# A change to a kernel

A Trainium2 kernel in raw Bass. Each change is traced through the code before it is run; then its result is given, and at the end why.

## The inputs

From the reference program:

~~~python
D_MODEL = 1024
BATCH = 1
SEQ = 2048
DEPTH = 1
N_MIXERS = 4
EPS = 1e-6
Q_BLOCK = 128
CHUNK = 64
ML_HEADS = 8
ML_DV = D_MODEL // ML_HEADS
ML_DQK = D_MODEL // (2 * ML_HEADS)
SB_HEADS = 16
SB_DH = D_MODEL // SB_HEADS
FX_HEADS = 16
FX_DH = D_MODEL // FX_HEADS
GLA_HEADS = 4
GLA_DK = D_MODEL // (2 * GLA_HEADS)
GLA_DV = D_MODEL // GLA_HEADS
GLA_RANK = 16
GLA_TAU = 16.0
D_FF = ((8 * D_MODEL + 3 * 256 - 1) // (3 * 256)) * 256
ML_IN = 2 * ML_HEADS * ML_DQK + 2 * ML_HEADS * ML_DV + 2 * ML_HEADS
SB_IN = 3 * SB_HEADS * SB_DH
FX_IN = 4 * FX_HEADS * FX_DH + FX_HEADS
GLA_IN = 2 * GLA_HEADS * GLA_DK + 2 * GLA_HEADS * GLA_DV + GLA_RANK
kernel_name = 'hybrid_mlstm_stickbreak_fox_gla_trunk'
_drawn_inputs = setup_inputs
def setup_inputs(seed: int = 0) -> dict:
    key = jax.random.key(seed)
    keys = jax.random.split(key, 26)
    f32 = jnp.float32
    def nrm(i, shape, scale):
        return jax.random.normal(keys[i], shape, f32) * scale
    n_ml = len(range(0, DEPTH, N_MIXERS))
    n_sb = len(range(1, DEPTH, N_MIXERS))
    n_fx = len(range(2, DEPTH, N_MIXERS))
    n_gla = len(range(3, DEPTH, N_MIXERS))
    d = D_MODEL
    ml_b_if = jnp.concatenate([
        jnp.broadcast_to(nrm(10, (n_ml, ML_HEADS), 0.1), (n_ml, ML_HEADS)),
        jnp.linspace(3.0, 6.0, ML_HEADS, dtype=f32)[None, :] + nrm(11, (n_ml, ML_HEADS), 0.1)], axis=-1)
    return {
        'x': nrm(0, (BATCH, SEQ, d), 1.0),
        'mix_norm_g': 1.0 + nrm(1, (DEPTH, d), 0.05),
        'ffn_norm_g': 1.0 + nrm(2, (DEPTH, d), 0.05),
        'ffn_w_gate': nrm(3, (DEPTH, d, D_FF), d ** -0.5),
        'ffn_w_up': nrm(4, (DEPTH, d, D_FF), d ** -0.5),
        'ffn_w_down': nrm(5, (DEPTH, D_FF, d), D_FF ** -0.5),
        'ml_w_in': nrm(6, (n_ml, d, ML_IN), d ** -0.5),
        'ml_b_if': ml_b_if,
        'ml_norm_g': 1.0 + nrm(7, (n_ml, ML_HEADS * ML_DV), 0.05),
        'ml_w_out': nrm(8, (n_ml, ML_HEADS * ML_DV, d), (ML_HEADS * ML_DV) ** -0.5),
        'sb_w_in': nrm(9, (n_sb, d, SB_IN), d ** -0.5),
        'sb_w_out': nrm(12, (n_sb, SB_HEADS * SB_DH, d), (SB_HEADS * SB_DH) ** -0.5),
        'fx_w_in': nrm(13, (n_fx, d, FX_IN), d ** -0.5),
        'fx_b_f': jnp.linspace(2.0, 5.0, FX_HEADS, dtype=f32)[None, :] + nrm(14, (n_fx, FX_HEADS), 0.1),
        'fx_q_norm_g': 1.0 + nrm(15, (n_fx, FX_DH), 0.05),
        'fx_k_norm_g': 1.0 + nrm(16, (n_fx, FX_DH), 0.05),
        'fx_w_out': nrm(17, (n_fx, FX_HEADS * FX_DH, d), (FX_HEADS * FX_DH) ** -0.5),
        'gla_w_in': nrm(18, (n_gla, d, GLA_IN), d ** -0.5),
        'gla_w_gate_up': nrm(19, (n_gla, GLA_RANK, GLA_HEADS * GLA_DK), GLA_RANK ** -0.5),
        'gla_b_gate': nrm(20, (n_gla, GLA_HEADS * GLA_DK), 0.1),
        'gla_norm_g': 1.0 + nrm(21, (n_gla, GLA_HEADS * GLA_DV), 0.05),
        'gla_w_out': nrm(22, (n_gla, GLA_HEADS * GLA_DV, d), (GLA_HEADS * GLA_DV) ** -0.5),
    }
def setup_inputs(seed=0):
    import zlib
    import numpy as np
    out = dict(_drawn_inputs(seed))
    spreads = {}
    factors = {}
    for name, (base, spread) in spreads.items():
        noise = np.random.default_rng([zlib.crc32(name.encode()), seed]).standard_normal(out[name].shape)
        drawn = base * np.exp(spread * noise) if base else spread * noise
        out[name] = jnp.asarray(drawn.astype(out[name].dtype))
    for name, factor in factors.items():
        out[name] = (out[name] * factor).astype(out[name].dtype)
    return out
~~~

## The kernel

This version passes the check below. Parts that the changes do not touch are left out, as marked.

~~~python
from contextlib import ExitStack
import concourse.bass as bass
from concourse import mybir
F32 = mybir.dt.float32
F32R = mybir.dt.float32r
BF16 = mybir.dt.bfloat16
ALU = mybir.AluOpType
ACT = mybir.ActivationFunctionType
AX_X = mybir.AxisListType.X
P = 128
D = 1024
SEQ = 2048
# ... lines 13 to 17 left out
KD = D // P
HALVES = 2
TOK = SEQ // HALVES
TILES = TOK // P
# ... lines 22 to 24 left out
BLOCKS = 24
GROUPS = FF // (2 * P)
# ... lines 27 to 31 left out
PG = BLOCKS // 2
PU = 7 * PG
# ... lines 34 to 57 left out
def down_load_of(kind, n):
    return next(i for i, (k, a, b, _) in enumerate(DOWN_LOADS) if k == kind and a <= n < b)
# ... lines 60 to 65 stand in the diff
def act_at(h, g, i):
    n = (2 * i - 1 + g if i < 3 else 2 + 2 * g + i) if g < 2 else 4 * g + i
    return h * 4 * PG + n
def dve_at(h, g, i):
    n = (g + 1 if i == 1 else 2 * g + i + 1) if g < 2 else 3 * g + i
    return h * 3 * PG + n
def sum_at(h, g, i):
    n = (2 * g + i if i < 3 else 2 * i - 1 + g) if g < 2 else 4 * g + i
    return h * 4 * PG + n
# ... lines 75 to 80 left out
def mlstm_layer(nc, x, mix_norm_g, ffn_norm_g, w_gate, w_up, w_down, w_in, b_if, norm_g, w_out, out):
# ... lines 82 to 88 left out
    with ExitStack() as ctx:
        def sem(name):
            return ctx.enter_context(nc.semaphore(name))
# ... lines 92 to 106 left out
        r_v = region(TILES * HEADS * VW * 4)
# ... lines 108 to 111 left out
        u_hi = place("u_hi", r_u, [P, TBS, KD, NB], F32R)
        u_lo = place("u_lo", r_u + 32 * KB, [P, TBS, KD, NB], F32R)
# ... lines 114 to 117 left out
        x_in = [place(f"x_in{i}", at, [P, D], F32) for i, at in enumerate(x_at)]
        gain1 = place("gain1", r_q + 12 * KB, [P, D], F32)
        t_rows0 = [place(f"t_rows0_{i}", r_u + (16 + 2 * i) * KB, [P, NB], F32) for i in range(3)]
        raw_first = place("raw_first", r_c + 24 * KB, [P, KD, 2 * P], F32)
        pring_at = [r_a + 12 * KB, r_q + 8 * KB, r_b + 8 * KB, r_q, r_q + 4 * KB, r_q + 12 * KB]
        pring = [place(f"pring{i}", at, [P, 2, NB], F32R) for i, at in enumerate(pring_at)]
        raw = [place(f"raw{s}", at, [P, KD, 2 * P], F32) for s, at in enumerate((r_b, r_v + 16 * KB))]
        pkept = [[place(f"pkept{s}_{i}", r_q + at * KB, [P, NB], F32) for i, at in enumerate(ats)]
# ... lines 126 to 147 left out
        res = place("res", r_v, [P, TILES, D], F32)
        gain2 = place("gain2", r_a + 8 * KB, [P, D], F32)
        xn2 = [place(f"xn2_{s}", r_a + 4 * KB * s, [P, D], F32) for s in range(2)]
        raw_f = [[place(f"raw_f{f}{s}", (r_b if f == 0 else r_q + 24 * KB) + 4 * KB * s, [P, KD, P], F32)
                  for s in range(2)] for f in range(2)]
        ring_at = [r_b + 8 * KB, r_b + 12 * KB, r_a + 12 * KB, r_q, r_q + 4 * KB, r_q + 8 * KB, r_q + 12 * KB]
        ring = [place(f"ring{i}", at, [P, 2, NB], F32R) for i, at in enumerate(ring_at)]
        kept_at = [[r_v + (16 + 2 * i) * KB for i in range(7)],
                   [r_q + (16 + 2 * i) * KB for i in range(4)] + [r_a + 2 * KB * i for i in range(3)]]
        kept = [[place(f"kept{b}_{i}", at, [P, NB], F32) for i, at in enumerate(kept_at[b])] for b in range(2)]
        g_in = [place(f"g_in{i}", r_b + 2 * KB * i, [P, NB], F32) for i in range(4)]
        def blocks(name, *runs):
            ats = [at + 2 * KB * i for at, n in runs for i in range(n)]
            return [place(f"{name}_{n}", at, [P, NB], F32) for n, at in enumerate(ats)]
# ... lines 162 to 166 left out
        colt = small("colt", [P, TILES, 72])
# ... lines 168 to 172 left out
        if_raw = small("if_raw", [P, KD, 2 * HEADS])
# ... lines 174 to 176 left out
        m_prev = small("m_prev", [HEADS, TILES])
        nm_end = small("nm_end", [HEADS, TILES])
# ... lines 179 to 186 left out
        t2_first = [t_rows0[1]] + [place(f"t2_first{i}", r_u + at * KB, [P, NB], F32) for i, at in
                                   enumerate((22, 48, 50))]
# ... lines 189 to 192 left out
        proj_hbm = nc.dram_tensor("proj_hbm", [HALVES, 3, TILES, P, 8, P], F32, kind="Internal").ap()
        def banks(b, n=1):
            return ps[:, b:b + n, :].rearrange("p b n -> p (b n)")
        EPS_SET, IDENT_SET, PICK_SET, CONST_SET = 1, 3, 6, 12
# ... lines 197 to 201 left out
        qkc_loaded = [sem(f"qkc_loaded{s}") for s in range(2)]
        og_loaded = [sem(f"og_loaded{s}") for s in range(2)]
        vtc_loaded = sem("vtc_loaded")
        wo_loaded = [sem(f"wo_loaded{s}") for s in range(2)]
        raw_f_loaded = [[sem(f"raw_f_loaded{f}{s}") for s in range(2)] for f in range(2)]
# ... lines 207 to 212 stand in the diff
        bias_loaded = sem("bias_loaded")
        out_stored = sem("out_stored")
        last_stored = sem("last_stored")
        const_pool = sem("const_pool")
        const_dve = sem("const_dve")
# ... lines 218 to 238 left out
        p_fed = sem("p_fed")
        p_act = sem("p_act")
        p_dve = sem("p_dve")
        o_step = sem("o_step")
        o_gated = sem("o_gated")
# ... lines 244 to 246 left out
        colt_kept = sem("colt_kept")
# ... lines 248 to 250 left out
        dmat_done = sem("dmat_done")
# ... lines 252 to 257 left out
        num_kept = sem("num_kept")
# ... lines 259 to 266 left out
        v_kept = sem("v_kept")
# ... lines 268 to 326 left out
        def unit_read(stage, n):
            b = unit_bank(stage, n)
            part = "A" if n < 4 else part_of(stage, n)
            if part == "A":
                return banks(b, 2).rearrange("p (k t) -> p k t", k=KD)
# ... lines 332 to 350 left out
        def t_rows(stage, p):
# ... lines 352 to 354 left out
            early = rows_of(stage, p)
# ... lines 356 to 364 stand in the diff
            return slice(c * P, c * P + P)
# ... lines 366 to 375 left out
        def _(sp):
# ... lines 377 to 380 left out
            def load_x(h, i):
                slot, _ = x_slot(h, i)
                sp.dma_start(x_in[slot][:, :], x_rows[h * TILES + i]).then_inc(x_loaded[slot], 16)
# ... lines 384 to 391 left out
            def store_last(h):
                for a, i in enumerate(range(4, TILES)):
                    sp.wait_ge(added, past(h * 16 + 12 + a + 1))
                    sp.dma_start(out_rows[h * TILES + i, :, 0:NB], res[:, i, 0:NB]).then_inc(last_stored, 16)
            for h in range(HALVES):
# ... lines 397 to 416 left out
                for g in range(2, PG):
                    sp.wait_ge(p_lo_done, h * PU + unit_at(g - 2, 6) + 1)
                    load_raw(g)
                def load_qkc(c):
# ... lines 421 to 424 left out
                    sp.dma_start(qkc[c % 2][:, :, :], proj_hbm[h, 0, c]).then_inc(qkc_loaded[c % 2], 16)
# ... lines 426 to 433 left out
                def load_wo(jj, s):
                    if jj:
                        sp.wait_ge(wolo_done, h * 16 + 4 * s + 4)
                    sp.dma_start(wo_raw[s][:, :, :], w_out_k[:, 4 * s:4 * s + 4, NB * jj:NB * jj + NB])\
# ... lines 438 to 445 stand in the diff
                load_qkc(0)
                sp.wait_ge(p_fed, h * PU + unit_at(11, 3) + 1)
                load_wo(0, 1)
# ... lines 449 to 456 stand in the diff
                load_og(1)
                load_wo(1, 0)
                sp.wait_ge(colt_turned, h + 1)
# ... lines 460 to 465 stand in the diff
                    load_og(c)
# ... lines 467 to 488 left out
                for i, (_, _, _, after) in enumerate(DOWN_LOADS):
                    if i in LOAD_AT:
                        continue
# ... lines 492 to 524 left out
        def _(pool):
            nc.gpsimd.memset(eps[:, :], EPS).then_inc(const_pool, 1)
            nc.gpsimd.memset(ident[:, :], 0.0).then_inc(const_pool, 1)
            pool.wait_ge(const_pool, 2)
            nc.gpsimd.affine_select(out=ident[:, :], in_=ident[:, :], compare_op=ALU.not_equal, fill=1.0, base=0,
                                    pattern=[[-1, P]], channel_multiplier=1).then_inc(const_pool, 1)
            nc.gpsimd.memset(pick_src[:, :, :], 0.0).then_inc(const_pool, 1)
            for row in (0, 32):
                pool.wait_ge(const_pool, 4 + (1 if row else 0))
                nc.gpsimd.affine_select(out=pick_src[:, :, :], in_=pick_src[:, :, :], compare_op=ALU.not_equal,
                                        fill=1.0, base=-row, pattern=[[-1, HEADS], [0, P]], channel_multiplier=1)\
                    .then_inc(const_pool, 1)
            nc.gpsimd.memset(mask[:, :, :], 0.0).then_inc(const_pool, 1)
            nc.gpsimd.memset(not_first[:, :], 1.0).then_inc(const_pool, 1)
            nc.gpsimd.memset(m_end[:, :], 0.0).then_inc(const_pool, 1)
            nc.gpsimd.memset(state[:, :, :], 0.0).then_inc(const_pool, 1)
            pool.wait_ge(const_pool, 10)
            nc.gpsimd.affine_select(out=mask[:, :, :], in_=mask[:, :, :], compare_op=ALU.is_ge, fill=MASKED, base=0,
                                    pattern=[[0, 4], [1, P]], channel_multiplier=-1).then_inc(const_pool, 1)
            nc.gpsimd.memset(not_first[:, :].rearrange("p (c t) -> p c t", t=P)[:, :, 0:1], 0.0)\
                .then_inc(const_pool, 1)
# ... lines 546 to 555 left out
            for h in range(HALVES):
# ... lines 557 to 575 left out
                def store_block(g, k):
                    kind, j = g // 4, 2 * (g % 4) + (1 if k >= 2 else 0)
                    t = 1 if k in (1, 2) else 0
# ... lines 579 to 585 stand in the diff
                        pool.wait_ge(o_gated, done + 1)
                        store_block(g, 0)
                        pool.wait_ge(o_gated, done + 2)
                        store_block(g, 2)
# ... lines 590 to 599 stand in the diff
                        pool.wait_ge(p_dve, dve_at(h, g, 2))
                        store_block(g, 2)
                        pool.wait_ge(p_dve, dve_at(h, g, 3))
                        store_block(g, 1)
                        pool.wait_ge(p_act, act_at(h, g, 4))
                        store_block(g, 3)
                def load_res(q):
                    pool.sem_inc(pool_passed, 1)
# ... lines 608 to 614 stand in the diff
                    pool.wait_ge(res_added, out_at(h, i, 1))
                    pool.sem_inc(pool_passed, 1)
                    pool.dma_start(h_hbm[h * TILES + i], res[:, i, :]).then_inc(h_stored[i], 16)
                for c in range(TILES):
                    if c >= 3:
                        store_h(c - 3)
                    if c < 4:
                        pool.wait_ge(num_kept, h * 16 + c * 2 + 2)
# ... lines 623 to 641 left out
                for q in range(4):
                    pool.wait_ge(drained, past(h * NE + 3 * q))
                    pool.sem_inc(pool_passed, 1)
                    pool.dma_start(res[:, 2 * q:2 * q + 2, :],
                                   h_hbm[bass.ds(h * TILES + 2 * q, 2)].rearrange("t p d -> p t d"))\
                        .then_inc(res_loaded[q], 16)
                def store_out(first, half, after, rows=2):
                    cols_ = slice(half * NB, half * NB + NB)
                    for a, i in enumerate(range(first, first + 4, rows)):
                        pool.wait_ge(added, past(h * 16 + after + a + 1))
                        pool.sem_inc(pool_passed, 1)
                        pool.dma_start(out_rows[bass.ds(h * TILES + i, rows), :, cols_].rearrange("t p d -> p t d"),
# ... lines 654 to 660 left out
        def _(act):
# ... lines 662 to 669 left out
            def norm1_sum(h, i):
                slot, count = x_slot(h, i)
                act.wait_ge(x_loaded[slot], count)
                n = 2 * h * TILES + i
# ... lines 674 to 679 left out
            def proj_hi(h, n):
                g, q = unit_of(n)
                if g < 2 and q < 2:
                    act.wait_ge(first_loaded[g], h * 16 + 16)
                elif q in (0, 1, 6):
# ... lines 685 to 687 left out
                if n >= PRING:
                    act.wait_ge(p_fed, h * PU + n - PRING + 1)
# ... lines 690 to 694 left out
            act.wait_ge(const_pool, EPS_SET)
            for h in range(HALVES):
# ... lines 697 to 702 left out
                def gate_part(t, step):
                    g, a = (2 * h + t) * 14, (2 * h + t) * 7
                    now = slice(t * NB, t * NB + NB)
                    if step == 0:
# ... lines 707 to 710 left out
                    if step == 1:
# ... lines 712 to 715 left out
                    if step == 2:
                        act.wait_ge(gate_dve, g + 12)
                        nc.scalar.activation(t2[:, :], t2[:, :], ACT.Exp).then_inc(gate_act, 1)
                        nc.scalar.activation(cols[32:32 + HEADS, now], t0[:, :], ACT.Exp).then_inc(gate_act, 1)
                        act.wait_ge(gate_act, a + 5)
# ... lines 721 to 727 stand in the diff
                    if q in (0, 2, 3, 6):
                        act.wait_ge(p_fed, h * PU + unit_at(g, q) + 1)
                    if q == 0:
                        set_free(g)
                        nc.scalar.copy(k[0][:, :], banks(x_bank)).then_inc(p_act, 1)
                    if q == 2:
                        nc.scalar.copy(k[1][:, :], banks(x_bank)).then_inc(p_act, 1)
                    if q == 3:
                        nc.scalar.copy(k[2][:, :], banks(v_bank)).then_inc(p_act, 1)
                    if q == 6 and g in O_GROUPS:
                        nc.scalar.activation(k[3][:, :], banks(x_bank), ACT.Exp, scale=-1.0).then_inc(p_act, 1)
                    elif q == 6:
                        nc.scalar.copy(k[3][:, :], banks(x_bank)).then_inc(p_act, 1)
# ... lines 741 to 767 left out
                else:
# ... lines 769 to 775 left out
                    act.wait_ge(p_lo_done, h * PU + 4)
# ... lines 777 to 788 left out
                act.wait_ge(xn_done, st * TILES + TILES)
# ... lines 790 to 797 left out
                proj_hi(h, 7)
                gate_part(0, 0)
# ... lines 800 to 809 stand in the diff
                        act.wait_ge(o_step, step + 2)
                    else:
                        act.wait_ge(p_act, act_at(h, g, 4))
                        nc.scalar.activation(tile, tile, ACT.Ln, bias=1.0).then_inc(o_step, 1)
                        act.wait_ge(o_step, step + 1)
                    nc.scalar.activation(tile, tile, ACT.Exp, scale=-1.0).then_inc(o_gated, 1)
                def split_out(jj, k):
                    s = k // 4
                    if k % 4 == 0:
                        act.wait_ge(wo_loaded[s], h * 32 + 16 * (jj + 1))
                    nc.scalar.activation(wo[jj][0][:, k, :], wo_raw[s][:, k % 4, :], ACT.Copy,
# ... lines 821 to 828 stand in the diff
                                   .rearrange("p (k t) -> p k t", k=HEADS)).then_inc(v_kept, 1)
                def decay_matrix(c):
                    act.wait_ge(darg_done, h * 8 + c + 1)
                    for i in range(HEADS):
                        nc.scalar.activation(dmat[:, i, :], ps[:, spread_bank(c) + i // 4, (i % 4) * P:(i % 4) * P + P],
# ... lines 834 to 844 stand in the diff
                        keep_unit(g, q)
                    if n + PRING < PU:
                        proj_hi(h, n + PRING)
                    if g == PG - 1:
                        if q == 2:
                            split_out(0, 0)
                            split_out(0, 1)
# ... lines 852 to 865 stand in the diff
                        gate_part(1, 0)
                    for t in range(2):
                        for step in (1, 2):
                            if n == GATE_ACT[step] + GATE_NEXT * t:
                                gate_part(t, step)
# ... lines 871 to 875 left out
                def keep_num(c):
# ... lines 877 to 879 left out
                    nc.scalar.copy(num[:, :, :].rearrange("p (g a) n -> p a g n", a=2)[:, :, 0:3, :],
                                   ps[:, 6:8, 0:3 * VW].rearrange("p a (g n) -> p a g n", g=3)).then_inc(num_kept, 1)
                    act.wait_ge(state_done, h * 32 + c * 4 + 4)
                    nc.scalar.copy(num[:, 6:8, :], ps[:, 2:4, 2 * VW:3 * VW]).then_inc(num_kept, 1)
                def squares(c):
                    act.wait_ge(num_kept, h * 16 + c * 2 + 2)
                    if c:
                        act.wait_ge(h_turned, h * 8 + c)
# ... lines 888 to 893 stand in the diff
                def norm2_sum(i):
                    n = (st + 1) * TILES + i
# ... lines 896 to 899 left out
                for c in range(TILES):
                    if c > 1:
                        decay_matrix(c)
                    if c:
                        hg_high(c - 1)
                    if c == 1:
                        act.wait_ge(p_fed, h * PU + PU)
                    if c == 2:
                        split_out(1, 4)
                        split_out(1, 5)
# ... lines 910 to 913 left out
                    if c + 1 < TILES:
                        keep_v(c + 1)
# ... lines 916 to 921 stand in the diff
                    s, slot = q % 2, q % RING
                    if q < 4:
                        act.wait_ge(raw_f_loaded[0][s], h * (16 * GROUPS) + n * 16 + 16)
                    elif q >= 12:
# ... lines 926 to 1037 left out
        def _(dve):
# ... lines 1039 to 1061 left out
            def sum_early(stage, p):
                early, late = rows_of(stage, p), rows_of(stage, 4 + p)
                t1r, t2r, _ = t_rows(stage, p)
                dve.wait_ge(xn_done, stage * TILES + 4 + p + 1)
# ... lines 1066 to 1074 left out
            def proj_lo(h, n):
                g, q = unit_of(n)
                dve.wait_ge(p_hi_done, h * PU + n + 1)
# ... lines 1078 to 1083 left out
            def proj_sums(h, g, step):
                w = raw[g % 2]
                lower, upper, first, second = slice(0, 4), slice(4, 8), slice(0, P), slice(P, 2 * P)
                if step == 0:
# ... lines 1088 to 1090 left out
                    if g >= 2:
                        dve.wait_ge(p_lo_done, h * PU + unit_at(g, 0) + 1)
# ... lines 1093 to 1095 left out
                if step == 1:
                    if g >= 2:
                        dve.wait_ge(p_lo_done, h * PU + unit_at(g, 1) + 1)
# ... lines 1099 to 1101 left out
                if step == 2:
                    dve.wait_ge(p_lo_done, h * PU + unit_at(g, 3) + 1)
# ... lines 1104 to 1120 left out
            dve.wait_ge(const_pool, PICK_SET)
            nc.vector.tensor_copy(pick[:, :, :], pick_src[:, :, :]).then_inc(const_dve, 1)
            nc.vector.tensor_copy(ident_b[:, :], ident[:, :]).then_inc(const_dve, 1)
            for h in range(HALVES):
# ... lines 1125 to 1134 left out
                def gate_part(t, step):
# ... lines 1136 to 1138 left out
                    if step == 0:
                        dve.wait_ge(bias_loaded, 48)
                        dve.wait_ge(const_pool, CONST_SET)
# ... lines 1142 to 1197 left out
                def add_unit(g, q):
                    k = pkept[g % 2]
                    x_bank, v_bank = 2 * (g % 3), 2 * (g % 3) + 1
                    kept_, bank, after = {1: (0, v_bank, 1), 4: (2, x_bank, 3), 5: (1, v_bank, 2)}[q]
                    dve.wait_ge(p_fed, h * PU + unit_at(g, q) + 1)
                    dve.wait_ge(p_act, act_at(h, g, after))
                    nc.vector.tensor_tensor(k[kept_][:, :], banks(bank), k[kept_][:, :], ALU.add).then_inc(p_dve, 1)
                if h == 0:
# ... lines 1206 to 1226 left out
                    add_unit(0, 1)
# ... lines 1228 to 1230 left out
                    add_unit(1, 1)
# ... lines 1232 to 1238 left out
                else:
# ... lines 1240 to 1247 left out
                    add_unit(0, 1)
# ... lines 1249 to 1251 left out
                    add_unit(1, 1)
# ... lines 1253 to 1271 left out
                def split_out(jj, k):
                    dve.wait_ge(wohi_done, h * 16 + 8 * jj + k + 1)
                    nc.vector.scalar_tensor_tensor(out=wo[jj][1][:, k, :], in0=wo_raw[k // 4][:, k % 4, :],
                                                   scalar=head_g[:, k:k + 1], in1=wo[jj][0][:, k, :].bitcast(F32),
# ... lines 1276 to 1282 stand in the diff
                        g, q = unit_of(n + PRING)
                        if q == 0:
# ... lines 1285 to 1291 left out
                    for t in range(2):
                        for step in range(2, 10):
                            if n == GATE_DVE[step] + GATE_NEXT * t:
                                gate_part(t, step)
                    if n == unit_at(PG - 1, 3):
                        split_out(0, 0)
                        split_out(0, 1)
                    if n == unit_at(PG - 1, 4):
                        split_out(0, 2)
                        split_out(0, 3)
                    if n == COLT_AT + 2:
                        dve.wait_ge(colt_turned, h + 1)
                        nc.vector.tensor_copy(colt[:, :, :],
                                              ps[:, 6:8, :].rearrange("p b (c n) -> p (b c) n", n=P)[:, :, 0:72])\
                            .then_inc(colt_kept, 1)
                def weigh(c):
# ... lines 1308 to 1310 left out
                    dve.wait_ge(qkc_loaded[c % 2], h * 64 + 16 * (c // 2) + 16)
# ... lines 1312 to 1317 left out
                def weigh_scores(c):
                    dve.wait_ge(s_done, h * 8 + c + 1)
                    dve.wait_ge(dmat_done, h * 64 + c * 8 + 8)
# ... lines 1321 to 1323 left out
                def gate_heads(c):
                    dve.wait_ge(h_turned, h * 8 + c + 1)
                    dve.wait_ge(og_loaded[c % 2], h * 64 + 16 * (c // 2) + 16)
                    nc.vector.tensor_tensor(og[c % 2][:, :, :], banks(4, 2).rearrange("p (k t) -> p k t", k=KD),
# ... lines 1328 to 1338 left out
                def head_scale_a(c):
                    p0 = h * 88 + c * 11
                    dve.wait_ge(num_kept, h * 16 + c * 2 + 2)
# ... lines 1342 to 1378 left out
                def norm2_rows(i):
# ... lines 1380 to 1384 left out
                    norm_rows((st + 1) * TILES + i, res[:, i, :], gain2[:, :], rows_of(st + 1, i)[:, :] if i >= 6
                              else res[:, i, :])
                for c in range(TILES):
                    weigh(c)
                    weigh_scores(c)
                    if c == 0:
                        for k in range(4, 8):
                            split_out(0, k)
# ... lines 1393 to 1397 left out
                        hg_low(c - 1)
# ... lines 1399 to 1404 stand in the diff
                        add_out(c - 1, 0)
                    if c in (1, 2):
                        for k in range(4 * c - 4, 4 * c):
                            split_out(1, k)
# ... lines 1409 to 1506 left out
                def feed_added(n, q, b):
                    x0, v0 = (2, 0) if b == 0 else (4, 6)
                    k = kept[b]
                    act_at = h * (10 * GROUPS) + n * 10
# ... lines 1511 to 1513 left out
                    def into(out_, bank, after):
                        dve.wait_ge(kept_act, act_at + after)
                        nc.vector.tensor_tensor(k[out_][:, :], banks(bank), k[out_][:, :], ALU.add).then_inc(kept_dve, 1)
                    def times(up, gate, after_act, after):
                        dve.wait_ge(kept_act, act_at + after_act)
# ... lines 1519 to 1541 left out
                    if q == 13:
                        dve.wait_ge(kept_act, act_at + 10)
# ... lines 1544 to 1573 left out
        def _(pe):
# ... lines 1575 to 1585 left out
            def turn_unit(stage, n):
# ... lines 1587 to 1596 left out
                if n < 4:
                    pe.wait_ge(xn_done, stage * TILES + n + 1)
# ... lines 1599 to 1628 left out
            pe.wait_ge(const_pool, IDENT_SET)
            for h in range(HALVES):
                st = 2 * h
                def project(n, k0=0, k1=4):
                    g, q = unit_of(n)
                    kind = FEED[q]
                    bank = 2 * (g % 3) + (0 if kind in ON_X else 1)
                    if k0 == 0:
                        pe.wait_ge(p_lo_done, h * PU + n + 1)
                    if kind == "P1" and g >= 3:
                        pe.wait_ge(p_act, act_at(h, g - 3, 4))
                    if kind == "P2" and g >= 3:
                        pe.wait_ge(p_dve, dve_at(h, g - 3, 3))
                    if kind == "P6":
                        pe.wait_ge(p_act, act_at(h, g, 1))
                    if kind == "P5":
                        pe.wait_ge(p_dve, dve_at(h, g, 1))
                    if kind == "P7":
                        pe.wait_ge(p_act, act_at(h, g, 2))
                    if kind == "P3":
                        pe.wait_ge(p_act, act_at(h, g, 3))
                    if kind == "P4":
                        pe.wait_ge(p_dve, dve_at(h, g, 2))
                    fresh = kind in ("P1", "P2", "P5")
                    w = pring[n % PRING]
                    for k in range(k0, k1):
                        now = slice(k * P, k * P + P)
                        pe.matmul(banks(bank), w[:, 0, now], moved(kind, 1, k), start=(fresh and k == 0), stop=False,
                                  skip_group_check=True)
                        pe.matmul(banks(bank), w[:, 0, now], moved(kind, 0, k), start=False, stop=False,
                                  skip_group_check=True)
                        last = pe.matmul(banks(bank), w[:, 1, now], moved(kind, 0, k), start=False, stop=(k == 3),
                                         skip_group_check=True)
                    if k1 == 4:
                        last.then_inc(p_fed, 1)
                def gates(t, first=0, last_=24):
                    pe.wait_ge(if_lo_done, h + 1)
                    steps = []
                    for k in range(KD):
# ... lines 1668 to 1670 left out
                    for i, (k, m) in list(enumerate(steps))[first:last_]:
# ... lines 1672 to 1681 left out
                project(0, 0, 2)
# ... lines 1683 to 1685 left out
                project(0, 2, 4)
# ... lines 1687 to 1689 left out
                project(1, 0, 2)
                if h:
                    turn_unit(st, 6)
                project(1, 2, 4)
                project(2, 0, 2)
                if h == 0:
                    turn_unit(st, 6)
                project(2, 2, 4)
                if h:
                    turn_unit(st, 7)
                project(3, 0, 2)
                project(3, 2, 4)
                pe.wait_ge(p_dve, dve_at(h, 0, 1))
# ... lines 1703 to 1712 left out
                project(4, 0, 2)
# ... lines 1714 to 1716 left out
                project(4, 2, 4)
                turn_unit(st, 11)
                project(5, 0, 2)
                turn_unit(st, 12)
                project(5, 2, 4)
# ... lines 1722 to 1724 left out
                turn_unit(st, 14)
                turn_unit(st, 15)
# ... lines 1727 to 1733 stand in the diff
                                  start=True, stop=False, skip_group_check=True)
                        for i in range(4):
                            last = pe.matmul(ps[:, spread_bank(c) + half, i * P:i * P + P], pick[:, 4 * half + i, :],
                                             negm[:, now], start=False, stop=(i == 3), skip_group_check=True)
                    last.then_inc(darg_done, 1)
                def scores(c):
# ... lines 1740 to 1745 stand in the diff
                            last = pe.matmul(ps[:, 6 + a, g * P:g * P + P], qkc[c % 2][r, 4 + g, :],
                                             qkc[c % 2][r, g, :], start=True, stop=True, skip_group_check=True)
                    last.then_inc(s_done, 1)
                def weights(c):
                    if c:
                        pe.wait_ge(state_done, h * 32 + c * 4)
                    for g in range(4):
                        pair = pick[:, :, :].rearrange("p h c -> p (h c)")[:, 2 * g * P + DQK:2 * g * P + DQK + P]
                        last = pe.matmul(ps[:, 2, g * P:g * P + P], pair, wint[:, tile_cols(c)],
                                         start=(g == 0), stop=(g == 3), skip_group_check=True)
                    last.then_inc(wint_spread, 1)
                    for g in range(4):
                        last = pe.transpose(ps[:, 3, g * P:g * P + P], qkc[c % 2][:, 4 + g, :], ident[:, :])
# ... lines 1759 to 1790 stand in the diff
                        for c in range(TILES):
                            last = pe.transpose(ps[:, 6 + c // 4, (c % 4) * P:(c % 4) * P + P], cols[:, tile_cols(c)],
                                                ident[:, :])
                        last.then_inc(colt_turned, 1)
                def state_sums(c):
                    pe.wait_ge(v_kept, h * 8 + c + 1)
                    pe.wait_ge(ones_set, h * 2 + (1 if c == 0 else 2))
                    pe.wait_ge(qw_done, h * 8 + c + 1)
                    pe.wait_ge(dec_done, h * 8 + c + 1)
                    pe.wait_ge(kw_done, h * 8 + c + 1)
                    for g in range(4):
                        for a in range(2):
                            pe.matmul(ps[64 * a:64 * a + 64, 2 + g // 2, (g % 2) * VW:(g % 2) * VW + VW],
                                      kw[:, 2 * g + a, :], v1[c % 2][:, 2 * g + a, :], start=(g % 2 == 0), stop=True,
                                      skip_group_check=True)
                def outputs(c):
                    pe.wait_ge(sd_done, h * 8 + c + 1)
                    def home(g, a):
                        return ps[:, 6 + a, g * VW:g * VW + VW] if g < 3 else ps[:, 2 + a, 2 * VW:3 * VW]
                    for g in range(4):
                        for a in range(2):
                            r = slice(64 * a, 64 * a + 64)
                            pe.matmul(home(g, a), qw[r, g, :], state[r, g, :], start=(g == 0), stop=False,
                                      skip_group_check=True)
                    for g in range(4):
                        for a in range(2):
                            last = pe.matmul(home(g, a), dmat[:, 2 * g + a, :], v1[c % 2][:, 2 * g + a, :],
                                             start=False, stop=True, skip_group_check=True)
                    last.then_inc(n_done, 1)
                def turn_heads(c):
                    pe.wait_ge(h_done, h * 8 + c + 1)
                    for i in range(HEADS):
                        last = pe.transpose(ps[:, 4 + i // 4, (i % 4) * P:(i % 4) * P + P], hrow[:, i, :],
                                            ident[:, :])
                    last.then_inc(h_turned, 1)
                def out_tile(c, jj, k0, k1):
                    if k0 == 0:
                        pe.wait_ge(hglo_done, h * 8 + c + 1)
                        pe.wait_ge(wolo_done, h * 16 + 8 * jj + 8)
                        if c:
                            pe.wait_ge(res_added, out_at(h, c - 1, jj))
                    last = three_passes(banks(jj), [(hg_hi[c % 3][:, k, :], hg_lo[c % 3][:, k, :], wo[jj][0][:, k, :],
# ... lines 1833 to 1859 stand in the diff
                pe.wait_ge(num_kept, h * 16 + 16)
                turn_unit(st + 1, 0)
                turn_unit(st + 1, 1)
                out_tile(6, 1, 0, KD)
                pe.wait_ge(hg_done, h * 8 + 8)
                turn_unit(st + 1, 2)
                out_tile(7, 0, 0, KD)
                out_tile(7, 1, 0, 6)
                turn_unit(st + 1, 3)
                out_tile(7, 1, 6, KD)
                turn_unit(st + 1, 4)
                def feed(n, q, b, k0=0, k1=4):
# ... lines 1872 to 1875 left out
                    act_at = h * (10 * GROUPS) + n * 10
                    at = h * (14 * GROUPS) + n * 14
                    if kind == "P6":
                        pe.wait_ge(kept_act, act_at + 1 + s)
                    if kind == "P5":
                        pe.wait_ge(kept_dve, at + 1 + s)
                    if kind == "P7":
                        pe.wait_ge(kept_act, act_at + 4 + s)
                    if kind == "P3":
                        pe.wait_ge(kept_act, act_at + 6 + s)
# ... lines 1886 to 1897 left out
                def feed_group(n, b, is_second=False):
                    first = isinstance(n, int) and n == 0
                    for q in range(14):
# ... lines 1901 to 1904 left out
                        if first and q < 4:
# ... lines 1906 to 1909 left out
                            continue
# ... lines 1911 to 1973 left out
~~~

## The check

Each version is built for the chip and then run in the instruction-level simulator with its race detector on. The run must end, and the outputs must be finite and agree with the reference within bounds. A version can fail by a data race, a semaphore race, a deadlock, NaN or inf, wrong values, a read of memory that it has not written, or a refusal by the build. The simulator fills memory that was never written with NaN and refuses most reads of bytes that still belong to an earlier tile.

## Change 1, to the kernel above

~~~diff
--- before.py
+++ after.py
@@ -60,6 +60,8 @@
 def unit_at(g, q):
     if g < 2:
         return 2 * g + q if q < 2 else 4 + g if q == 2 else 3 + 4 * g + q
+    if g == PG - 1 and q > 4:
+        return 7 * g + 11 - q
     return 7 * g + q
 def unit_of(n):
     return next((g, q) for g in range(PG) for q in range(7) if unit_at(g, q) == n)
@@ -207,6 +209,7 @@
         down_loaded = [sem(f"down_loaded{i}") for i in range(len(DOWN_LOADS))]
         g_loaded = [sem(f"g_loaded{i}") for i in range(4)]
         p_stored = [sem(f"p_stored{s}") for s in range(2)]
+        p_last_stored = sem("p_last_stored")
         ops_stored = [sem(f"ops_stored{b}") for b in range(2)]
         h_stored = [sem(f"h_stored{i}") for i in range(TILES)]
         res_loaded = [sem(f"res_loaded{s}") for s in range(4)]
@@ -356,9 +359,9 @@
             t2r = t2_second[p] if second else t2_first[p]
             return early[:, 0:NB], t2r[:, :], early[:, NB:D]
         def v_bank(c):
-            return (6, 0)[c] if c < 2 else 4
+            return 6 if c < 2 else 4
         def spread_bank(c):
-            return 0 if c == 0 else 4
+            return 0 if c < 2 else 4
         def gate_bank(t):
             return 7 if t else 1
         def tile_cols(c):
@@ -438,8 +441,8 @@
                         .then_inc(wo_loaded[s], 16)
                 sp.wait_ge(p_lo_done, h * PU + unit_at(10, 6) + 1)
                 load_wo(0, 0)
-                for s in range(2):
-                    sp.wait_ge(p_stored[s], h * 384 + 256)
+                sp.wait_ge(p_stored[0], h * 384 + 256)
+                sp.wait_ge(p_stored[1], h * 368 + 256)
                 sp.wait_ge(p_fed, h * PU + unit_at(11, 1) + 1)
                 load_vtc(0)
                 sp.wait_ge(p_fed, h * PU + unit_at(11, 2) + 1)
@@ -449,8 +452,8 @@
                 sp.wait_ge(p_fed, h * PU + unit_at(11, 4) + 1)
                 load_qkc(1)
                 load_vtc(1)
-                for s in range(2):
-                    sp.wait_ge(p_stored[s], h * 384 + 384)
+                sp.wait_ge(p_stored[0], h * 384 + 384)
+                sp.wait_ge(p_stored[1], h * 368 + 368)
                 load_og(0)
                 load_vtc(2)
                 load_qkc(2)
@@ -460,6 +463,7 @@
                 sp.dma_start(gain2[:, :], ffn_norm_g[0:1, :].partition_broadcast(P)).then_inc(gain_loaded, 16)
                 load_wo(1, 1)
                 load_og(2)
+                sp.wait_ge(p_last_stored, h * 16 + 16)
                 for c in range(3, TILES):
                     load_qkc(c)
                     load_vtc(c)
@@ -579,7 +583,7 @@
                     pool.sem_inc(pool_passed, 1)
                     pool.dma_start(proj_hbm[h, kind, 4 * t:4 * t + 4, :, j, :].rearrange("c p n -> p c n"),
                                    pkept[g % 2][k][:, :].rearrange("p (c n) -> p c n", n=P))\
-                        .then_inc(p_stored[g % 2], 16)
+                        .then_inc(p_last_stored if (g, k) == (PG - 1, 1) else p_stored[g % 2], 16)
                 for g in range(PG):
                     if g in O_GROUPS:
                         done = h * 16 + 4 * (g - 8)
@@ -590,10 +594,9 @@
                         if g == PG - 1:
                             pool.wait_ge(p_stored[0], h * 384 + 384)
                             nc.gpsimd.memset(v1[0][:, :, DV:VW], 1.0).then_inc(ones_set, 1)
-                        pool.wait_ge(o_gated, done + 3)
-                        store_block(g, 1)
-                        pool.wait_ge(o_gated, done + 4)
-                        store_block(g, 3)
+                        for i, k in enumerate((1, 3) if g < PG - 1 else (3, 1)):
+                            pool.wait_ge(o_gated, done + 3 + i)
+                            store_block(g, k)
                     else:
                         pool.wait_ge(p_dve, dve_at(h, g, 1))
                         store_block(g, 0)
@@ -608,7 +611,7 @@
                     pool.dma_start(res[:, 2 * q:2 * q + 2, :],
                                    x_rows[bass.ds(h * TILES + 2 * q, 2)].rearrange("t p d -> p t d"))\
                         .then_inc(res_loaded[q], 16)
-                pool.wait_ge(p_stored[1], h * 384 + 384)
+                pool.wait_ge(p_stored[1], h * 368 + 368)
                 nc.gpsimd.memset(v1[1][:, :, DV:VW], 1.0).then_inc(ones_set, 1)
                 pool.wait_ge(p_fed, h * PU + PU)
                 def store_h(i):
@@ -721,7 +724,9 @@
                         nc.scalar.copy(wint[0:HEADS, now], t2[:, :]).then_inc(gate_act, 1)
                 def set_free(g):
                     if g >= 2:
-                        act.wait_ge(p_stored[g % 2], h * 384 + 64 * (g // 2))
+                        act.wait_ge(p_stored[g % 2], h * (368 if g % 2 else 384) + 64 * (g // 2))
+                    if g == 1 and h:
+                        act.wait_ge(p_last_stored, h * 16)
                 def keep_unit(g, q):
                     k = pkept[g % 2]
                     x_bank, v_bank = 2 * (g % 3), 2 * (g % 3) + 1
@@ -800,10 +805,10 @@
                 op_hi(st, 14)
                 op_hi(st, 15)
                 def sigmoid(g, i, k):
-                    step = h * 28 + 7 * (g - 8) + 2 * i
+                    step = h * 28 + 7 * (g - 8) + 2 * i - (1 if g == PG - 1 and i == 3 else 0)
                     tile = pkept[g % 2][k][:, :]
                     if k != 3:
-                        act.wait_ge(p_dve, dve_at(h, g, i + 1))
+                        act.wait_ge(p_dve, dve_at(h, g, {0: 1, 2: 2, 1: 3}[k]))
                         nc.scalar.activation(tile, tile, ACT.Exp, scale=-1.0).then_inc(o_step, 1)
                         act.wait_ge(o_step, step + 1)
                         nc.scalar.activation(tile, tile, ACT.Ln, bias=1.0).then_inc(o_step, 1)
@@ -821,8 +826,10 @@
                                          scale=head_g[:, k:k + 1]).then_inc(wohi_done, 1)
                 def keep_v(c):
                     act.wait_ge(v_turned, h * 8 + c + 1)
-                    if c < 2:
-                        act.wait_ge(p_stored[c], h * 384 + 384)
+                    if c == 0:
+                        act.wait_ge(p_stored[0], h * 384 + 384)
+                    elif c == 1:
+                        act.wait_ge(p_stored[1], h * 368 + 368)
                     else:
                         act.wait_ge(n_done, h * 8 + c - 1)
                     nc.scalar.copy(v1[c % 2][:, :, 0:DV], banks(v_bank(c), 2)
@@ -834,11 +841,8 @@
                                              ACT.Exp, bias=colt[:, c, i:i + 1]).then_inc(dmat_done, 1)
                 for n in range(2, PU):
                     g, q = unit_of(n)
-                    if n == PU - 1:
-                        act.wait_ge(colt_kept, h + 1)
-                        decay_matrix(0)
-                        for k in range(4, 8):
-                            split_out(0, k)
+                    if (g, q) == (PG - 1, 5):
+                        continue
                     if n == 5:
                         keep_unit(*unit_of(6))
                     if n > 6:
@@ -852,14 +856,23 @@
                         if q == 3:
                             split_out(0, 2)
                             split_out(0, 3)
-                        if q == 5:
+                        if q == 4:
+                            act.wait_ge(colt_kept, h + 1)
                             keep_v(0)
+                            decay_matrix(0)
+                            sigmoid(g, 1, 2)
+                            split_out(0, 4)
+                            split_out(0, 5)
+                        if q == 6:
+                            sigmoid(g, 2, 3)
+                            split_out(0, 6)
+                            split_out(0, 7)
                     if g in O_GROUPS:
                         if q == 2:
                             sigmoid(g, 0, 0)
-                        if q == 5:
+                        if g < PG - 1 and q == 5:
                             sigmoid(g, 1, 2)
-                        if q == 6:
+                        if g < PG - 1 and q == 6:
                             sigmoid(g, 2, 1)
                             sigmoid(g, 3, 3)
                     if n == GATE_NEXT_ACT:
@@ -888,6 +901,8 @@
                     nc.scalar.activation(hrow[:, :, :], num[:, :, 0:DV], ACT.Square).then_inc(sq_done, 1)
                 def hg_high(c):
                     act.wait_ge(hg_done, h * 8 + c + 1)
+                    if c == 2:
+                        act.wait_ge(p_last_stored, h * 16 + 16)
                     if c >= 3:
                         act.wait_ge(outp_done, out_at(h, c - 3, 1))
                     nc.scalar.copy(hg_hi[c % 3][:, :, :], og[c % 2][:, :, :]).then_inc(hghi_done, 1)
@@ -916,6 +931,8 @@
                     if c == 0:
                         decay_matrix(1)
                     head_rstd(c)
+                    if c == 0:
+                        sigmoid(PG - 1, 3, 1)
                     for k in ((), range(0, 4), range(6, 8))[c] if c < 3 else ():
                         split_out(1, k)
                 def feed_hi(n, q):
@@ -1276,7 +1293,7 @@
                                                    op0=ALU.mult, op1=ALU.subtract).then_inc(wolo_done, 1)
                 for n in range(2, PU):
                     g, q = unit_of(n)
-                    if n >= 6 and q in (1, 4, 5):
+                    if n >= 6 and q in (1, 4, 5) and (g, q) != (PG - 1, 5):
                         add_unit(g, q)
                     if n + PRING < PU:
                         proj_lo(h, n + PRING)
@@ -1399,6 +1416,8 @@
                     update_state(c)
                     head_scale_a(c)
                     head_scale_b(c)
+                    if c == 0:
+                        add_unit(PG - 1, 5)
                     if c >= 3:
                         norm2_rows(c - 3)
                     if c:
@@ -1727,7 +1746,9 @@
                 pe.wait_ge(gate_dve, 2 * h * 14 + 5)
                 def spread(c):
                     now = tile_cols(c)
-                    if c != 1:
+                    if c == 1:
+                        pe.wait_ge(dmat_done, h * 64 + 8)
+                    if c > 1:
                         pe.wait_ge(v_kept, h * 8 + c + 1)
                     for half in range(2):
                         pe.matmul(banks(spread_bank(c) + half), ident_b[:, :], mask[:, :, :].rearrange("p a t -> p (a t)"),
@@ -1740,6 +1761,8 @@
                     pe.wait_ge(qkc_loaded[c % 2], h * 64 + 16 * (c // 2) + 16)
                     if c:
                         pe.wait_ge(num_kept, h * 16 + c * 2)
+                    if c < 2:
+                        pe.wait_ge(v_kept, h * 8 + c + 1)
                     for g in range(4):
                         for a in range(2):
                             r = slice(64 * a, 64 * a + 64)
@@ -1759,32 +1782,31 @@
                     last.then_inc(k_turned, 1)
                 def turn_v(c):
                     pe.wait_ge(vtc_loaded, h * 128 + 16 * c + 16)
+                    if c == 1:
+                        pe.wait_ge(num_kept, h * 16 + 2)
                     if c >= 2:
                         pe.wait_ge(hg_done, h * 8 + c - 1)
                     b = v_bank(c)
                     for i in range(HEADS):
                         last = pe.transpose(ps[:, b + i // 4, (i % 4) * P:(i % 4) * P + P], vtc[:, i, :], ident[:, :])
                     last.then_inc(v_turned, 1)
-                def first_chunk_beside(q):
-                    if q == 4:
-                        pe.wait_ge(const_pool, CONST_SET)
-                        pe.wait_ge(const_dve, 2)
-                        pe.wait_ge(colt_kept, h + 1)
-                        turn_v(0)
-                    if q == 5:
-                        pe.wait_ge(p_act, act_at(h, PG - 3, 4))
-                        pe.wait_ge(p_dve, dve_at(h, PG - 3, 3))
-                        spread(0)
-                        scores(0)
-                        pe.wait_ge(p_act, act_at(h, PG - 2, 4))
-                        pe.wait_ge(p_dve, dve_at(h, PG - 2, 3))
-                        weights(0)
-                for n in range(6, PU):
+                def first_chunk_beside():
+                    pe.wait_ge(const_pool, CONST_SET)
+                    pe.wait_ge(const_dve, 2)
+                    pe.wait_ge(colt_kept, h + 1)
+                    turn_v(0)
+                    pe.wait_ge(p_act, act_at(h, PG - 3, 4))
+                    pe.wait_ge(p_dve, dve_at(h, PG - 3, 3))
+                    spread(0)
+                    pe.wait_ge(p_act, act_at(h, PG - 2, 4))
+                    pe.wait_ge(p_dve, dve_at(h, PG - 2, 3))
+                    weights(0)
+                for n in range(6, PU - 2):
                     if n == unit_at(0, 6):
                         pe.wait_ge(op_lo_done, st * OP_UNITS + OP_UNITS)
                     project(n)
-                    if unit_of(n)[0] == PG - 1:
-                        first_chunk_beside(unit_of(n)[1])
+                    if n == PU - 3:
+                        first_chunk_beside()
                     if n == COLT_AT:
                         pe.wait_ge(gate_act, (2 * h + 2) * 7)
                         pe.wait_ge(gate_dve, (2 * h + 2) * 14)
@@ -1833,27 +1855,34 @@
                                                      wo[jj][1][:, k, :]) for k in range(k0, k1)], k0 == 0, k1 == KD)
                     if k1 == KD:
                         last.then_inc(outp_done, 1)
-                for c in range(TILES):
-                    if c:
+                project(PU - 2, 0, 2)
+                scores(0)
+                project(PU - 2, 2, 4)
+                state_sums(0)
+                outputs(0)
+                spread(1)
+                weights(1)
+                turn_v(1)
+                project(PU - 1)
+                scores(1)
+                pe.wait_ge(p_act, h * 4 * PG + 4 * PG)
+                pe.wait_ge(p_dve, h * 3 * PG + 3 * PG)
+                for c in range(1, TILES):
+                    if c > 1:
                         spread(c)
                         scores(c)
                         weights(c)
                     if c >= 3:
                         out_tile(c - 3, 1, 0, 4)
-                    if c:
-                        pe.wait_ge(dmat_done, h * 64 + c * 8 + 8)
-                        turn_heads(c - 1)
+                    pe.wait_ge(dmat_done, h * 64 + c * 8 + 8)
+                    turn_heads(c - 1)
                     if c >= 3:
                         out_tile(c - 3, 1, 4, KD)
                     state_sums(c)
                     outputs(c)
-                    if c == 0:
-                        pe.wait_ge(p_act, h * 4 * PG + 4 * PG)
-                        pe.wait_ge(p_dve, h * 3 * PG + 3 * PG)
                     if c + 1 < TILES:
                         turn_v(c + 1)
-                    if c:
-                        out_tile(c - 1, 0, 0, KD)
+                    out_tile(c - 1, 0, 0, KD)
                 out_tile(5, 1, 0, KD)
                 turn_heads(7)
                 pe.wait_ge(state_done, h * 32 + 32)
~~~

### Trace

1. Hunks in diff order.
- `unit_at`: for g=11 the units q=5 and q=6 trade places, so (11,6)=82 and (11,5)=83, with PU=84.
- New semaphore `p_last_stored`, which takes the store of block (11,1) away from `p_stored[1]`. Half totals become 384 for slot 0 and 368 for slot 1.
- `v_bank(1)` moves from 0 to 6; `spread_bank(1)` moves from 4 to 0.
- SP waits use 368; a `p_last_stored` wait comes before the `c >= 3` loads.
- Pool: block order 3 then 1 for g=11; the v1[1] wait is 368.
- ACT: `set_free`, `sigmoid` step numbers, `keep_v`, the tail of the unit loop, a wait in `hg_high(2)`, and `sigmoid(11,3,1)` moved into chunk 0.
- DVE: `add_unit(11,5)` moves after `head_scale_b(0)`.
- PE: waits in `spread`, `scores` and `turn_v`; `first_chunk_beside` loses `scores(0)`; the units loop stops at PU-2; a hand-written chunk 0 and start of chunk 1.

2. Unit numbering. For g=11, q=5 gives 77+6=83 and q=6 gives 77+5=82, so `unit_of` stays a bijection. `load_raw` uses `unit_at(g - 2, 6)` with g-2 at most 9, and `unit_at(10, 6)` is unchanged. P4 (q=6) waits on the q=4 add, `dve_at(h, 11, 2)`, and P3 (q=5) waits on the q=3 copy, `act_at(h, 11, 3)`; neither depends on the other. The trigger lines for `proj_sums` step 2 are left out; its own wait names only unit (g,3).

3. Store counts. Slot 1 serves g=1,3,5,7,9,11 with four stores of 16 each, which is 384 less one store, so 368. `set_free(3)` in half 1 waits for 368+64, which is all of half 0 plus g=1. For g=1 in half 1 the new wait `p_last_stored, h * 16` covers the withheld store. These counts agree.

4. Could the order on Pool lock? Pool reaches `store_block(11, 1)` only at `o_gated` done+4, issued by ACT after `head_rstd(0)`. Chunk 0 needs `ones_set` h*2+1, whose memset stands before that store. `ones_set` h*2+2 is first needed by `state_sums(1)`, which PE issues after `project(PU - 1)`. `sigmoid(11,3,1)` needs DVE's `add_unit(11, 5)`, which needs p_fed 84, and PE gets there after `turn_v(1)` with num_kept h*16+2. The only left-out place for ACT's `keep_num` call in the chunk loop is before `keep_v(1)`, which fits. No cycle shows in the printed lines.

5. The step values in `sigmoid`. For g=11 the calls run i=0 (k=0), i=1 (k=2), i=2 (k=3), i=3 (k=1). Bases are 0, 2, 4 and 6-1=5 above h*28+21. The k=3 case adds one step, so after it the count is 5, and the last call waits for 5+1 and then 5+2. Correct, total 28 per half. The DVE map `{0: 1, 2: 2, 1: 3}` names adds q=1, q=4 and q=5, as in `add_unit`.

6. PSUM banks. Group 11 owns banks 4 and 5 (2*(11%3)=4). `turn_v(0)` uses 6 and 7, `spread(0)` 0 and 1 after group 9 is drained, `weights(0)` 2 and 3 after group 10 is drained. `scores(0)` writes 6 and 7 and now waits `v_kept` h*8+1. `spread(1)` rewrites 0 and 1 after `dmat_done` h*64+8, when all eight heads of chunk 0 are read. `turn_v(1)` on 6 and 7 follows num_kept h*16+2, and `scores(1)` waits v_kept h*8+2. `turn_heads(0)` writes 4 and 5 after the full `p_act` and `p_dve` totals. Banks close.

7. Moved reads in PE: who orders `qkc`? In the passing code `scores(0)` ran before `weights(0)`, and `scores` contains `pe.wait_ge(qkc_loaded[c % 2], h * 64 + 16 * (c // 2) + 16)`. In the new `first_chunk_beside` the order is `turn_v(0)`, `spread(0)`, `weights(0)`; `scores(0)` comes later, between the halves of `project(PU - 2)`. `weights(0)` contains `pe.transpose(ps[:, 3, g * P:g * P + P], qkc[c % 2][:, 4 + g, :], ident[:, :])`. Does `weights` wait for the load itself? Its whole body is printed: `if c: pe.wait_ge(state_done, ...)`, four matmuls of `pick` and `wint`, `wint_spread`, four transposes, `k_turned`. There is no `qkc_loaded` wait.

8. Is the load ordered some other way? PE's earlier waits in `first_chunk_beside` for h=0 are: `const_pool`, `const_dve` 2, `colt_kept` 1, `vtc_loaded` 16, `p_act` and `p_dve` of groups 9 and 10. SP issues `load_vtc(0)` after p_fed reaches `unit_at(11, 1) + 1` = 79, and after p_fed 80 it issues `load_qkc(0)` on `qkc_loaded[0]`. The `vtc` semaphore belongs to an earlier, separate DMA. The Trainium skill's DMA page says that DMAs through the same engine are not ordered on completion and that only a full completion count shows data landed. None of `colt_kept`, group 9 or group 10 depends on `qkc_loaded[0]`; DVE's `weigh(0)` does wait on it, but PE meets `qw_done` only in `state_sums(0)`, later. So PE reads qkc[0] with nothing ordering it after the DMA write: unit 81, `turn_v(0)` and `spread(0)` give time but no order.

9. Same question for chunk 1. `weights(1)` stands before `scores(1)`, and reads qkc[1]. Its `state_done` 4 follows chunk 0's work, which waited on `qkc_loaded[0]` only; the load of qkc[1] signals `qkc_loaded[1]`, first awaited by PE in `scores(1)`. A second unordered read. For c >= 2 the loop runs `scores(c)` before `weights(c)`, so those are covered.

10. Remaining places. SP's `load_og(0)` formerly followed all of `p_stored`, which implied unit 83 fed; now 368 implies only unit 82 fed. Whether og, num or hrow share bytes with `pring[5]` (`r_q + 12 * KB`, unit 83) or `pkept[1][1]` lies in left-out placements and is not claimed. `hg_high(2)` and the `c >= 3` loads do wait on `p_last_stored`.

11. Weighing. Counts, step numbers and banks close and no cycle appears. The fault found is the transposes in `weights(0)`, and again in `weights(1)`, reading qkc before any wait on its load semaphore. This missing order exists on every schedule, whatever the timing, and the race detector should meet it in the first half before any output. Wrong or NaN values would be only its consequence. The forecast is a data race.

Verdict before the run: it fails with a data race (chance of passing: 4 in 100).

### Result

The version failed with a data race.

~~~text
RaceCondition: Single-core race (core 0)
READ(qkc0_91) without proper synchronization with prior op WRITE(qkc0_91) that updates qkc_loaded0 to 16, but this READ only waited on qkc_loaded0 >= 0. The prior op is SDMA packets on HWDGE queue of SP (qSPDynamicHW) engines 0,1,2,3,4,5,6,7,8,9,10,11,12,13,14,15 (#26 on engine 0).
Prior Instruction I-262 :  SP DMACopy wait:S[p_fed]>=80 out=[dt.float32@qkc0_91_set:[[1024, 128], [1, 1024]]] in=[dt.float32@proj_hbm_set:[[1024, 128], [1, 1024]]] queue=qSPDynamicHW mode=Copy oob_is_err=True cce_op=AluOpType.bypass single_packet=False ant_dge_precooked=True  update:S[qkc_loaded0]+=16
Current Instruction I-11255 :  PE Matmult out=[dt.float32@ps_set+1536:[[4096, 128], [1, 128]]] in=[dt.float32@ident_194_set:[[128, 128], [1, 128]], dt.float32@qkc0_91_set+512:[[1024, 128], [1, 128]]] start_tensor_calc=True stop_tensor_calc=True is_transpose=True tile_size=(128, 128) tile_position=(0, 0) 
~~~

## Trying a fix

Steps 7 and 8 of the trace found this fault: I-11255 is the transpose in `weights(0)`, I-262 is `load_qkc(0)` behind `p_fed` 80, and PE had waited for `qkc_loaded0 >= 0`, not 16. Step 9 names its twin. `weights(1)` also lost the `num_kept` wait of `scores(1)`; both waits belong in `weights`.

~~~diff
--- before.py
+++ after.py
@@ -1771,5 +1771,7 @@
                     last.then_inc(s_done, 1)
                 def weights(c):
+                    pe.wait_ge(qkc_loaded[c % 2], h * 64 + 16 * (c // 2) + 16)
                     if c:
+                        pe.wait_ge(num_kept, h * 16 + c * 2)
                         pe.wait_ge(state_done, h * 32 + c * 4)
                     for g in range(4):
~~~

Both early calls of `weights` now follow their loads. `num_kept` 2 also keeps `weights(1)` off banks 2 and 3 until ACT has copied `home(3, a)`. Neither wait closes a cycle: SP issues both loads by `p_fed` 82, and `turn_v(1)` already needs that count. The main risk is a hidden overlap: `load_og(0)`, `num` or `hrow` against `pring[5]` or `pkept[1][1]`, whose last uses moved later. A pass is somewhat more likely than not. Chance of passing: 64 in 100.

The patched version passed the check.

The run bears out that the load wait in `weights` cures the reported read of qkc[0]; by the code the same line orders the read of qkc[1]. The run also shows that the two added waits cause no deadlock; the patched version was not run on a chip. No run tested the `num_kept` hunk alone, so its need rests on the code. For c >= 2 both waits only repeat those of `scores(c)`. In `weights(0)` the load wait also holds back the four `wint` matmuls, which do not read `qkc`. The forecast's overlap risk was a guess at left-out placements.

## Why change 1 failed

The deciding rule is on the Trainium skill's DMA page: only the full count shows that the data landed. Before the change `scores` ran first on PE, and its waits protected `weights` as well.

The second fault, which no run reported, has its own rule: a bank × quadrant may be rewritten by another engine only after its last reader's completion. `state_done` 4 releases ACT's copy of `ps[:, 2:4, 2 * VW:3 * VW]`; it does not show that the copy has ended.

A chip would be harmed too: PE could transpose stale bytes. The second fault could also raise a PSUM collision, by the skill's PSUM page (not run).

The trace in hindsight. The forecast was right. Steps 7 and 8 decided it, and the message names their pair. Step 9's second unordered read, of qkc[1], was real in the failing version; the patched version closes it.

Step 6 is false in "Banks close." It never tests `weights(1)`, which writes banks 2 and 3. Its `state_done` 4 is also what ACT waits for before reading those banks, so ACT's second `num_kept` copy is unordered with it; the `num_kept` wait comes only later, in `turn_v(1)`. Step 11 repeats it in "banks close".

Step 4's place for `keep_num` rested on left-out lines. Step 10's doubt about shared bytes stands unchanged in the patched version, so the simulator did not object to it.

To carry over. When a block that waits on a load or a drain is moved behind another block on the same engine, list each wait it used to supply and check that every one that guards the reads and writes of the block now in front is still supplied, by a wait of its own or by another wait ahead of it.
